# Gated linear attention block followed by gated causal convolution block

A Trainium2 kernel in Tile, and a series of changes to it. Each change is traced through the code, then its result is given.

The kernel projects 512 prompt and 64 sample tokens through weight blocks split into high and low float32r parts, using three matmul products per pair and sum-and-difference block schemes. Projected q, k and r blocks, except the last three r blocks of head 3, go to the DRAM buffer `pd` and v parts to `vd`. A loop over four heads then builds decay factors, scores, outputs and states, while calls of `tile` keep the remaining projections running on TensorE. SBUF and PSUM tiles share slots by tag, with one to three slots per tag in the head loop's pool `gp`, and semaphores generated from the traced reads and writes order the engines. A normalised, gated convolution stage and a last projection follow, with residual additions.

## The inputs

The reference program's inputs, by name, type and shape:

~~~text
x_prompt: float32 [1, 512, 2048]
x_sample: float32 [1, 64, 2048]
state_gla: float32 [1, 1, 4, 256, 512]
state_conv: float32 [1, 1, 30, 2048]
norm_g: float32 [2, 2048]
final_norm_g: float32 [2048]
gla_w_in: float32 [1, 2048, 6160]
gla_w_a2: float32 [1, 16, 1024]
gla_b_a: float32 [1, 1024]
gla_norm_g: float32 [1, 2048]
gla_w_out: float32 [1, 2048, 2048]
conv_w_in: float32 [1, 2048, 6144]
conv_b_in: float32 [1, 6144]
conv_w: float32 [1, 31, 2048]
conv_b: float32 [1, 2048]
conv_ln_g: float32 [1, 2048]
conv_ln_b: float32 [1, 2048]
conv_w_out: float32 [1, 2048, 2048]
~~~

## The kernel

This version passes the check below. Parts that the changes do not touch are left out, as marked.

~~~python
from contextlib import nullcontext
import numpy as np
import concourse.bacc as _bacc
import concourse.bass as bass
import concourse.mybir as mybir
from concourse.bass_utils import run_bass_kernel_spmd
from concourse.masks import make_identity
from concourse.tile import TileContext
F32 = mybir.dt.float32
F32R = mybir.dt.float32r
AF = mybir.ActivationFunctionType
ALU = mybir.AluOpType
PSUM = bass.MemoryType.PSUM
P = 128
D = 2048
KT = 16
TP = 512
TS = 64
T = TP + TS
HT = T // 2
H = 4
DKH = 256
DVH = 512
RANK = 16
EPS = 1e-6
PRIO = 400
WARM = 9
SQ_EARLY = 4
SIDE = 7
ZB = 8
Z_AFTER = (7,)
GN = 16.0
W = 31
PAD = 30
UX = PAD + TP + PAD + TS
CW = UX - PAD
S_OFF = PAD + TP + PAD
PC_G0, PC_G1, PC_GF, PC_BA, PC_GN = 0, 16, 32, 48, 56
PC_BIN, PC_CB, PC_LG, PC_LB, PC_CW = 72, 120, 136, 152, 168
PC_A = PC_CW
PC_ST = PC_CW + 16 * W
PC_N = PC_ST + 16 * PAD
def emit(nc, tc, x, wg, wa1, wa2, wgo, wc, wco, par, s0, y, sp_out, ss_out, cv_out):
# ... lines 44 to 50 left out
    def v2(ap):
        return ap.rearrange("p (h t) -> p h t", h=2)
    def pm(ps):
        return ps[:, :, :HT]
    pools = []
    def pool(name, bufs=1, **kw):
        cm = tc.tile_pool(name=name, bufs=bufs, **kw)
        p = cm.__enter__()
        pools.append(cm)
        return p
# ... lines 61 to 67 left out
    def psum_pool(key, name, bufs):
        psum[key] = tc.tile_pool(name=name, bufs=bufs, space=PSUM)
        return psum[key].__enter__()
    def psum_close(*keys):
        for key in keys:
            psum.pop(key).__exit__(None, None, None)
# ... lines 74 to 77 left out
    pr = cp.tile([P, PC_N], F32, name="pr")
    ident = cp.tile([P, P], F32, name="ident")
    onesr = cp.tile([P, P], F32R, name="onesr")
    ones = onesr.bitcast(F32)
    eps = cp.tile([P, 1], F32, name="eps")
    nc.vector.memset(eps, EPS)
    def col(base, i=0):
        return pr[:, base + i : base + i + 1]
    def tmp(name, w=T, dt=F32):
        return s2.tile([P, w], dt, tag="s2", name=name)
# ... lines 88 to 92 left out
    def load_raw(src, half, name, p=None, tag="raw"):
        raw = (p or wraw).tile([P, 8, P], F32, tag=tag, name=name)
        state["dma"] = nc.sync.dma_start(raw, src[:, half * 8 : half * 8 + 8, :])
        return raw
    def to_unit(i, raw, w=8, src=None):
        hi = whl.tile([P, 8, P], F32R, tag="whi", name=f"whi{i}")
        lo = whl.tile([P, 8, P], F32R, tag="wlo", name=f"wlo{i}")
        with tc.high_priority(offset=PRIO):
            nc.scalar.activation(hi[:, :w, :], raw, AF.Copy)
            if src is None:
                nc.vector.tensor_tensor(lo[:, :w, :], raw, hi[:, :w, :].bitcast(F32), ALU.subtract)
            else:
                nc.scalar.activation(lo, raw, AF.Copy, scale=-1.0)
                nc.gpsimd.dma_start(lo, src, accum_op=ALU.add)
        ready[i] = (hi, lo)
    def plain_chunk(i, src, half):
# ... lines 109 to 111 left out
        raw = wraw.tile([P, 8, P], F32, tag="raw", name=f"raw{i}")
        hi = whl.tile([P, 8, P], F32R, tag="whi", name=f"whi{i}")
        lo = whl.tile([P, 8, P], F32R, tag="wlo", name=f"wlo{i}")
# ... lines 115 to 121 left out
    def plan_pair(w1, w2):
        d = {}
        def diff(out, a, b):
            with tc.high_priority(offset=PRIO):
                nc.vector.tensor_tensor(out, a, b, ALU.subtract)
        def u0(i):
            d["r1"] = load_raw(w1, 0, f"raw{i}")
            to_unit(i, d["r1"])
        def u1(i):
            r1 = d["r1"]
            d["r2"] = r2 = load_raw(w2, 0, f"rawx{i}", wx["p"], "rawx")
            t2 = wx["p"].tile([P, 4, P], F32, tag="t2", name=f"t2_{i}")
            diff(r1[:, :4, :], r2[:, :4, :], r1[:, :4, :])
            diff(t2, r2[:, 4:, :], r1[:, :4, :])
            diff(r1[:, 4:, :], r1[:, 4:, :], t2)
            to_unit(i, t2, w=4)
        def u2(i):
            r2 = d["r2"]
            diff(r2[:, :4, :], r2[:, 4:, :], r2[:, :4, :])
            to_unit(i, r2)
# ... lines 142 to 145 left out
        def diff(out, a, b):
            with tc.high_priority(offset=PRIO):
                nc.vector.tensor_tensor(out, a, b, ALU.subtract)
        def u0(i):
            d["r1"] = load_raw(w1, 0, f"raw{i}", sp, ra)
            to_unit(i, d["r1"], src=w1[:, :8, :])
        def u1(i):
            d["r2"] = load_raw(w2, 0, f"raw{i}")
            diff(d["r1"], d["r2"], d["r1"])
            to_unit(i, d["r1"])
        def u2(i):
            d["r3"] = load_raw(w2, 1, f"raw{i}", sp, "r3")
            diff(d["r2"], d["r3"], d["r2"])
            diff(d["r1"], d["r3"], d["r1"])
            to_unit(i, d["r1"])
        def u4(i):
            d["r4"] = load_raw(w1, 1, f"raw{i}")
            to_unit(i, d["r4"], src=w1[:, 8:, :])
        def u5(i):
            diff(d["r1"], d["r4"], d["r1"])
            to_unit(i, d["r1"])
        chunks.extend([u0, u1, u2, lambda i: to_unit(i, d["r2"]), u4, u5,
                       lambda i: to_unit(i, d["r3"], src=w2[:, 8:, :])])
    def ensure(n):
        while state["n"] < min(n, len(chunks), state["cap"]):
            i = state["n"]
            state["n"] += 1
            chunks[i](i)
# ... lines 174 to 186 left out
    def mm_chunk(ps, ci, half):
        hi, lo = ready.pop(ci)
        for kk in range(8):
            mm_k(ps, hi, lo, kk, half * 8 + kk)
    def new_slot(k, name):
        a = slot.tile([P, T], F32R, tag=f"ah{k}", name=f"{name}h{k}")
        b = slot.tile([P, T], F32R, tag=f"al{k}", name=f"{name}l{k}")
        return a, b
    LEAD = 4
    rot = {"n": 0}
    def bank(name):
        return psb.tile([P, 512], F32, tag="bank", name=name)[:, :HT]
    def main_tile(name):
        rot["n"] += 1
        if pool_s[0] is not None and rot["n"] % 3 == 0:
            return [pool_s[0].tile([P, 512], F32, tag="main", bufs=2, name=f"{name}_{j}")[:, :HT] for j in range(2)]
        return [bank(f"{name}_{j}") for j in range(2)]
    def run_groups(groups, evac, base):
        ci = base
        for g in groups:
            pst = [main_tile(f"ps{ci}_{b}") for b in range(len(g))]
            for half in range(2):
                for bi in range(len(g)):
                    ensure(ci + LEAD)
                    mm_chunk(pst[bi], ci, half)
                    ci += 1
                    if half == 1:
                        evac(g[bi], pst[bi])
    def plan(groups, srcf):
        for g in groups:
            for half in range(2):
                for b in g:
                    chunks.append(lambda i, w=srcf(b), half=half: plain_chunk(i, w, half))
    ops = {}
    def make_ops(src1, src2, name, engs, plain=False):
        tags = {"A11": 0, "S2": 2, "S3": 4, "S1": 6}
        ops.clear()
        def put(n, h, src):
            t = []
            for part in "hl":
                if n in tags:
                    t.append(slot.tile([P, T], F32R, tag=f"a{part}{tags[n] + h}", name=f"{name}{n}{part}{h}"))
                else:
                    tag = "S4" if n == "A21" else n
                    t.append(wx[tag].tile([P, T], F32R, tag=f"{tag}{part}{h}", name=f"{name}{n}{part}{h}"))
            t = [a.rearrange("p (k t) -> p k t", k=2) for a in t]
            ops.setdefault(n, [None, None])[h] = t
            nc.scalar.activation(t[0], src, AF.Copy)
            nc.vector.tensor_tensor(t[1], src, t[0].bitcast(F32), ALU.subtract)
        a = [(v[:, :, :HT], w[:, :, :HT], v[:, :, HT:], w[:, :, HT:])
             for v, w in ((src1(h), src2(h)) for h in range(2))]
        def sums(h):
            a11, a12, a21, a22 = a[h]
            sub = engs[h].tensor_tensor
            sub(a22, a21, a22, ALU.add)
            sub(a21, a11, a21, ALU.subtract)
            sub(a11, a22, a11, ALU.subtract)
            sub(a12, a12, a11, ALU.subtract)
            for n, src in (("S2", a11), ("S3", a21), ("S1", a22), ("S4", a12)):
                put(n, h, src)
# ... lines 247 to 254 left out
    def prod(dst, n, unit, o, start, stop):
        hi, lo = unit
        for k in range(4):
            a, b = (x[:, k % 2, :] for x in ops[n][k // 2])
            for i, (w, v) in enumerate(((hi, a), (hi, b), (lo, a))):
                nc.tensor.matmul(dst, w[:, o + k, :], v, start=start and k == 0 and i == 0,
                                 stop=stop and k == 3 and i == 2, skip_group_check=True)
    def plain8(dst, unit, start, stop, js=(0, 1)):
        hi, lo = unit
        for k in range(8):
            for i, (w, v) in enumerate(((hi, ah[8 + k]), (hi, al[8 + k]), (lo, ah[8 + k]))):
                for j in js:
                    nc.tensor.matmul(dst[j], w[:, k, :], v[:, j * HT : (j + 1) * HT],
                                     start=start[j] and k == 0 and i == 0, stop=stop[j] and k == 7 and i == 2,
                                     skip_group_check=True)
    def run_pair(c, f1, f2, addend, evac):
        c11, c21, c12 = (bank(f"c{n}_{f1}") for n in ("11", "21", "12"))
        pb = pool_s[0].tile([P, 512], F32, tag="main", bufs=2, name=f"cb_{f1}")[:, :HT]
# ... lines 273 to 302 left out
    def operand(n, k):
        if n in sums8:
            return [sums8[n][k // 2][:, part, k % 2, :] for part in range(2)]
        j = 0 if n in ("A11", "A12") else 1
        k += 8 if n in ("A12", "A22") else 0
        return [a[k][:, j * HT : (j + 1) * HT] for a in (ah, al)]
    def prod8(dst, n, unit, first):
        hi, lo = unit
        for k in range(8):
            a, b = operand(n, k)
            for i, (w, v) in enumerate(((hi, a), (hi, b), (lo, a))):
                nc.tensor.matmul(dst, w[:, k, :], v, start=first and k == 0 and i == 0,
                                 stop=k == 7 and i == 2, skip_group_check=True)
    def run_full(c, f1, f2, func, done, middle=None):
        c11, c12, c21 = (bank(f"d{n}_{f1}") for n in ("11", "12", "21"))
        pb = pool_s[0].tile([P, 512], F32, tag="main", bufs=2, name=f"db_{f1}")[:, :HT]
        sh = tmp(f"sh{f1}", HT)
        t1, t2 = tmp(f"ta{f1}"), tmp(f"tb{f1}")
        w = t2[:, HT:]
        def step(i, dst, n, first):
            ensure(c + i + LEAD)
            prod8(dst, n, ready.pop(c + i), first)
        add = nc.vector.tensor_tensor
        step(0, c11, "A11", True)
        nc.scalar.activation(sh, c11, AF.Copy)
        step(1, c12, "S1", True)
        if middle:
            middle()
        step(2, pb, "S2", True)
        add(sh, sh, pb, ALU.add)
        step(3, c21, "S3", True)
        add(w, sh, c21, ALU.add)
        add(w, w, c12, ALU.add)
# ... lines 336 to 347 left out
    def run_plain(c, f1, f2, addend, evac):
# ... lines 349 to 351 left out
        for n in range(2):
            hi, lo = ready.pop(c + n)
            for k in range(8):
                for i, (w, p) in enumerate(((hi, 0), (hi, 1), (lo, 0))):
                    for j in range(2):
                        a = ops[f"A{j + 1}{k // 4 + 1}"][k % 4 // 2][p][:, k % 2, :]
                        nc.tensor.matmul(pst[n][j], w[:, k, :], a, start=k == 0 and i == 0, stop=False,
                                         skip_group_check=True)
            ensure(c + 5 + n)
        for n in range(2):
            plain8(pst[n], ready.pop(c + 2 + n), (False, False), (True, True))
            ensure(c + 7 + n)
            evac((f1, f2)[n], pst[n], add[n])
    def col_sums(dst, sqs, c0, c1):
        mms = []
        for sq in sqs:
            if isinstance(sq, tuple):
                mms += [(onesr, sq[0]), (onesr, sq[1])]
            else:
                mms.append((ones, sq))
        for i, (w, sq) in enumerate(mms):
            nc.tensor.matmul(dst, w, sq[:, c0:c1], start=(i == 0), stop=(i == len(mms) - 1))
    def parts(src, name):
        hi, lo = tmp(f"{name}h", dt=F32R), tmp(f"{name}l", dt=F32R)
        nc.scalar.activation(hi, src, AF.Copy)
        nc.vector.tensor_tensor(lo, src, hi.bitcast(F32), ALU.subtract)
        return hi, lo
    def rstd_from(sqs, n, name, c0=0, c1=T):
        w = c1 - c0
        v = tmp(f"v_{name}", w)
        yv = stat.tile([P, w], F32, tag="rs", name=f"rs_{name}", bufs=2)
        t = tmp(f"t_{name}", w)
        mt = pool_a[0].tile([P, 2, 512], F32, tag="acc", name=f"m_{name}") if pool_s[0] is None else None
        for j in range(w // HT):
            if mt is None:
                m = pool_s[0].tile([P, 512], F32, tag="ms", bufs=2, name=f"m_{name}{j}")
            else:
                m = mt[:, j, :]
            js = slice(j * HT, (j + 1) * HT)
            col_sums(m[:, :HT], sqs, c0 + j * HT, c0 + (j + 1) * HT)
            nc.scalar.activation(t[:, js], m[:, :HT], AF.Ln, bias=eps, scale=1.0 / n)
            nc.vector.tensor_scalar(v[:, js], m[:, :HT], 1.0 / n, EPS, ALU.mult, ALU.add)
        nc.scalar.activation(yv, t, AF.Exp, scale=-0.5)
        nc.vector.tensor_tensor(t, yv, yv, ALU.mult)
        nc.vector.scalar_tensor_tensor(t, t, -0.5, v, ALU.mult, ALU.mult)
        nc.vector.scalar_tensor_tensor(yv, t, 1.5, yv, ALU.add, ALU.mult)
        return yv
    def blk(h, n, i):
        return 12 * h + {"q": 0, "k": 2, "v": 4, "r": 8}[n] + i
# ... lines 401 to 436 left out
    def last_u0(i, f):
        raw = load_raw(wco[f], 0, f"raw{i}")
        to_unit(i, raw)
        dt = (wraw if f == 15 else wx["p"]).tile([P, 8, P], F32R, tag="raw" if f == 15 else "rawx", name=f"d{f}")
        with tc.high_priority(offset=PRIO):
            nc.vector.tensor_tensor(raw[:, :4, :], raw[:, 4:, :], raw[:, :4, :], ALU.subtract)
            nc.scalar.activation(dt[:, :4, :], raw[:, :4, :], AF.Copy)
            nc.vector.tensor_tensor(dt[:, 4:, :], raw[:, :4, :], dt[:, :4, :].bitcast(F32), ALU.subtract)
        last_d[f] = (dt[:, :4, :], dt[:, 4:, :])
# ... lines 446 to 448 left out
    def page(i, shape, name, dt=F32):
        return sp.tile(shape, dt, tag=i if isinstance(i, str) else f"pg{i}", name=name)
    xq = {2 * h + 8 * b: page(i, [P, 2, T], f"xq{2 * h + 8 * b}")
          for h, (p0, p1) in enumerate(((0, 3), (1, 4), (2, 5), ("rb", "r3"))) for b, i in enumerate((p0, p1))}
    def xk(k, n=1):
        return xq[k - k % 2][:, k % 2 : k % 2 + n, :]
    def load_x(k, n):
        nc.sync.dma_start(xk(k, n), x[:, k : k + n, :])
    a1r = s2.tile([P, KT, RANK], F32, tag="s2", name="a1r")
# ... lines 458 to 470 left out
    ensure(4)
    group1 = state["dma"].ins
    make_identity(nc, ident)
    nc.vector.memset(ones, 1.0)
    warm = px.tile([P, 512], F32, tag="ms", bufs=2, name="warm")
    for _ in range(WARM):
        nc.tensor.matmul(warm[:, :P], ones, ones, start=True, stop=True)
    a1w = [page(6 + n, [P, 8, 96], f"a1w{n}", F32R) for n in range(2)]
    for half, aw in enumerate(a1w):
# ... lines 480 to 483 left out
    ssq = stat.tile([P, T], F32, tag="ssq", name="ssq0")
    def scaled_split(k, src, g, name):
        h, l = new_slot(k, name)
        ins = nc.scalar.activation(h, src, AF.Identity, scale=g)
        nc.vector.scalar_tensor_tensor(l, src, g, h.bitcast(F32), ALU.mult, ALU.subtract)
        ah[k], al[k] = h, l
        return ins
    def split(k, src, name):
        h, l = new_slot(k, name)
        nc.scalar.activation(h, src, AF.Copy)
        nc.vector.tensor_tensor(l, src, h.bitcast(F32), ALU.subtract)
        ah[k], al[k] = h, l
    def add_sq(acc, src, first, name, eng=nc.gpsimd):
        if first:
            nc.scalar.activation(acc, src, AF.Square)
        else:
            q = tmp(f"sq_{name}")
            nc.scalar.activation(q, src, AF.Square)
            eng.tensor_tensor(acc, acc, q, ALU.add)
    psA = main_tile("psA")
    ps0 = [main_tile(f"ps0_{b}") for b in range(2)]
    for k in range(KT):
        split15 = scaled_split(k, xk(k)[:, 0, :], col(PC_G0, k), "x").ins
    for half in range(2):
        for k in range(8 * half, 8 * half + 8):
            for a in (ah[k], al[k]):
                for j in range(2):
                    nc.tensor.matmul(psA[j][:96], a1w[half][:, k % 8, :], a[:, j * HT : (j + 1) * HT],
                                     start=(k == 0 and a is ah[k]), stop=(k == KT - 1 and a is al[k]))
        for b in range(2):
            mm_chunk(ps0[b], 2 * half + b, half)
# ... lines 515 to 521 left out
    a3f = s2.tile([96, T], F32, tag="s2", name="a3f")
# ... lines 523 to 545 left out
    def evac_scaled(ps, dst):
        for j in range(2):
            js = slice(j * HT, (j + 1) * HT)
            nc.vector.tensor_tensor(dst[:, js], ps[j], rstd0[:, js], ALU.mult)
    def evac_copy(ps, dst, func=AF.Copy):
        for j in range(2):
            nc.scalar.activation(dst[:, j * HT : (j + 1) * HT], ps[j], func)
# ... lines 553 to 555 left out
    def to_pd(evac):
        def f(b, ps):
            t = tmp(f"p{b}")
            evac(ps, t)
            nc.sync.dma_start(pd[b], t)
        return f
    state["cap"] = base_o + 1
    run_groups(gla_first[1:2], to_pd(evac_scaled), 4)
    for k in range(KT):
        xn = xk(k)[:, 0, :]
        nc.vector.scalar_tensor_tensor(xn, xn, col(PC_G0, k), rstd0, ALU.mult, ALU.mult)
        if k < 8 and k % 2:
            nc.sync.dma_start(xnd[k // 2], xk(k - 1, 2)[:, :, HT:])
        split(k, xn, "n")
# ... lines 570 to 585 left out
    def second_half(k, src):
        h, l = ah[k][:, HT:], al[k][:, HT:]
        nc.scalar.activation(h, src, AF.Copy)
        nc.vector.tensor_tensor(l, src, h.bitcast(F32), ALU.subtract)
    run_groups(gla_first[2:], to_pd(evac_copy), 10)
    for k in range(8):
        second_half(k, xa[k // 2][3][:, k % 2, :])
    def restore():
        for h in range(4):
            t = tmp(f"a21_{h}").rearrange("p (k t) -> p k t", k=2)
            nc.sync.dma_start(t, xnd[h])
            for k in range(2):
                second_half(2 * h + k, t[:, k, :])
    def psum_split(hi, lo, ps):
        nc.scalar.activation(hi, ps, AF.Copy)
        nc.vector.tensor_tensor(lo, ps, hi.bitcast(F32), ALU.subtract)
    def to_tok(src, dst, sample, name):
        pt = px.tile([P, 512], F32, tag="ms", bufs=2, name=f"pt{name}")
        for i in range(4):
            ins = nc.tensor.transpose(pt[:, i * P : (i + 1) * P], src[:, i * P : (i + 1) * P], ident).ins
        psum_split(dst[0], dst[1], pt.rearrange("p (i c) -> p i c", i=4))
        pt = px.tile([P, 512], F32, tag="ms", bufs=2, name=f"pu{name}")
        nc.tensor.transpose(pt[:TS, :P], src[:, TP:T], ident)
        psum_split(sample[0], sample[1], pt[:TS, :P])
        return ins
    def to_dram(b, t):
        nc.sync.dma_start(pd[b], t)
    def v_done(b, t):
        h, vt = b // 12, b % 12 - 4
        vs = [s2.tile([P, 4, P], F32R, tag="s2", name=f"v{b}_{n}") for n in range(2)]
        us = sp.tile([P, 2, P], F32R, tag="vs", name=f"vs{b}", bufs=2)
        to_tok(t, vs, (us[:TS, 0], us[:TS, 1]), f"v{b}")
        for n, u in enumerate(vs):
            dst = vd[h, n][:, :, vt * P : (vt + 1) * P]
            nc.sync.dma_start(dst[:, :4, :], u.bitcast(F32))
            nc.sync.dma_start(dst[:TS, 4, :], us[:TS, n].bitcast(F32))
    for i, (b, n) in enumerate(gla_pairs):
        run_full(base_p + 7 * i, b, b + 1, AF.Silu if n == "r" else AF.Copy, v_done if n == "v" else to_dram,
                 restore if i == len(gla_pairs) - 1 else None)
    sums8.clear()
    pools.pop().__exit__(None, None, None)
    big = pool("big", 1)
    gp = pool("gp")
    def load(b):
        t = tmp(f"ld{b}")
        nc.sync.dma_start(t, pd[b])
        return t
    hd = {}
    def decay(h):
# ... lines 635 to 638 left out
        c2 = gp.tile([P, 2, T], F32, tag="qk", name=f"c2_{h}", bufs=3)
        eq = gp.tile([P, 2, T], F32, tag="qk", name=f"eq{h}", bufs=3)
        for dt in range(2):
            f = 2 * h + dt
            for j in range(2):
                pz = px.tile([P, 512], F32, tag="ms", bufs=2, name=f"pz{f}_{j}")
                nc.tensor.matmul(pz[:, :HT], w2[:96, dt * P : (dt + 1) * P], a3[:96, j * HT : (j + 1) * HT],
                                 start=True, stop=True)
                nc.vector.tensor_scalar(eq[:, dt, j * HT : (j + 1) * HT], pz[:, :HT], col(PC_BA, f), -1.0,
                                        ALU.add, ALU.mult)
        nc.scalar.activation(c2, eq, AF.Abs)
        nc.scalar.activation(c2, c2, AF.Exp, scale=-1.0)
        nc.scalar.activation(c2, c2, AF.Ln, bias=1.0)
        nc.vector.scalar_tensor_tensor(eq, eq, 0.0, c2, ALU.max, ALU.add)
        for dt in range(2):
            for i in range(5):
                n = P if i < 4 else TS
                ts = slice(i * P, i * P + n)
                nc.vector.tensor_tensor_scan(c2[:, dt, ts], ones[:, :n], eq[:, dt, ts], 0.0, ALU.mult, ALU.add)
        sm = gp.tile([P, 2, 13], F32, tag="sm", name=f"sm{h}")
        ke = gp.tile([P, 2, 11], F32, tag="ke", name=f"ke{h}", bufs=2)
        km, ee = ke[:, :, :5], ke[:, :, 5:]
        r = sm[:, :, 0:4]
        tt = sm[:, :, 4:8]
        m = sm[:, :, 8:13]
        nc.vector.tensor_copy(r, c2[:, :, 63:TP:P])
        nc.vector.tensor_copy(tt, c2[:, :, 127:TP:P])
        for i in (2, 1, 0):
            nc.vector.tensor_tensor(tt[:, :, i : i + 1], tt[:, :, i : i + 1], tt[:, :, i + 1 : i + 2], ALU.add)
        nc.vector.tensor_tensor(m[:, :, 0:4], r, tt, ALU.subtract)
        nc.vector.tensor_scalar(m[:, :, 4:5], c2[:, :, T - 1 : T], -1.0, None, ALU.mult)
        nc.scalar.activation(km, m, AF.Exp, scale=1.0 / GN)
        o = 0
        for i in range(3):
            nc.vector.tensor_tensor(ee[:, :, o : o + 3 - i], m[:, :, i + 1 : 4],
                                    m[:, :, i : i + 1].broadcast_to([P, 2, 3 - i]), ALU.subtract)
            o += 3 - i
        nc.scalar.activation(ee, ee, AF.Exp, scale=-1.0 / GN)
        for dt in range(2):
            cv = c2[:, dt, :TP].rearrange("p (i t) -> p i t", i=4)
            nc.vector.tensor_tensor(cv, cv, r[:, dt, :].unsqueeze(2).broadcast_to([P, 4, P]), ALU.subtract)
        nc.scalar.activation(eq, c2, AF.Exp, scale=-1.0 / GN)
        nc.scalar.activation(c2, c2, AF.Exp, scale=1.0 / GN)
        d.update(eq=eq, ek=c2, km=km, ee=ee)
    def qk(h, name, dt):
        t = load(blk(h, name, dt))
        e = hd[h]["eq" if name == "q" else "ek"][:, dt, :]
        nc.vector.scalar_tensor_tensor(e, t, DKH ** -0.5 if name == "q" else 1.0, e, ALU.mult, ALU.mult)
    def causal(ap, n):
        nc.gpsimd.affine_select(out=ap, in_=ap, compare_op=ALU.is_ge, fill=0.0, base=0,
                                pattern=[[1, n]], channel_multiplier=-1)
    def products(a, b):
        return ((a[0], b[0]), (a[0], b[1]), (a[1], b[0]))
    OFFS = [0, 512, 896, 1152, 1280]
    def attention(h):
        d = hd[h]
        q, k = d["eq"], d["ek"]
        att = [gp.tile([P, 1344], F32R, tag=f"at{n}", name=f"at{n}{h}") for n in ("hi", "lo")]
        eo = 0
        first = None
        for i in range(5):
            n = TP - i * P if i < 4 else TS
            w = min(n, P)
            pa = px.tile([P, 512], F32, tag="ms", bufs=2, name=f"pa{h}_{i}")
            for dt in range(2):
                ins = nc.tensor.matmul(pa[:w, :w], k[:, dt, i * P : i * P + w], q[:, dt, i * P : i * P + w],
                                 start=(dt == 0), stop=(dt == 1)).ins
                first = first or ins
            if i < 3:
                for dt in range(2):
                    qs = tmp(f"qs{h}_{i}{dt}")
                    nc.vector.tensor_tensor(
                        qs[:, : n - P].rearrange("p (j t) -> p j t", t=P),
                        q[:, dt, (i + 1) * P : TP].rearrange("p (j t) -> p j t", t=P),
                        d["ee"][:, dt, eo : eo + 3 - i].unsqueeze(2).broadcast_to([P, 3 - i, P]), ALU.mult)
                    nc.tensor.matmul(pa[:, P:n], k[:, dt, i * P : (i + 1) * P], qs[:, : n - P],
                                     start=(dt == 0), stop=(dt == 1))
                eo += 3 - i
            o = OFFS[i]
            psum_split(att[0][:w, o : o + n], att[1][:w, o : o + n], pa[:w, :n])
            for t in att:
                causal(t[:w, o : o + w], w)
        d["qs"] = gp.tile([P, 2, TS], F32, tag="qs", name=f"qsm{h}")
        nc.vector.tensor_copy(d["qs"], q[:, :, TP:])
        d["att"] = att
        kd = [gp.tile([P, 5, DKH], F32R, tag=f"kd{n}", name=f"kd{n}{h}") for n in ("hi", "lo")]
        for dt in range(2):
            kt = tmp(f"kd{h}{dt}")
            for i in range(5):
                n = P if i < 4 else TS
                nc.scalar.activation(kt[:, i * P : i * P + n], k[:, dt, i * P : i * P + n], AF.Copy,
                                     scale=d["km"][:, dt, i : i + 1])
            js = slice(dt * P, (dt + 1) * P)
            ins = to_tok(kt, [t[:, :4, js] for t in kd], [t[:TS, 4, js] for t in kd], f"kd{h}{dt}")
        d["kd"] = kd
        return first, ins
    def output(h):
        d = hd[h]
        q, att, v = d["qs"], d["att"], d["v"]
        d["s0"] = s0t = gp.tile([P, 2, DVH], F32, tag="s0", name=f"s0_{h}")
        nc.sync.dma_start(s0t, s0[:, 2 * h : 2 * h + 2, :])
        ob = big.tile([P, 4, T], F32, tag="big", name=f"o{h}")
        sq = stat.tile([P, T], F32, tag="ssq", name=f"osq{h}")
        pairs = products(v, att)
        for vt in range(4):
            vc = slice(vt * P, vt * P + P)
            po = px.tile([P, 512], F32, tag="ms", bufs=2, name=f"po{h}{vt}")
            for i in range(4):
                for n, (a, b) in enumerate(pairs):
                    nc.tensor.matmul(po[:, i * P : TP], a[:, i, vc], b[:, OFFS[i] : OFFS[i] + TP - i * P],
                                     start=(i == 0 and n == 0), stop=(i == 3 and n == 2), skip_group_check=True)
            nc.scalar.activation(ob[:, vt, :TP], po, AF.Copy)
            po = px.tile([P, 512], F32, tag="ms", bufs=2, name=f"pq{h}{vt}")
            for dt in range(2):
                nc.tensor.matmul(po[:, :TS], s0t[:, dt, vt * P : (vt + 1) * P], q[:, dt, :],
                                 start=(dt == 0), stop=False)
            for n, (a, b) in enumerate(pairs):
                nc.tensor.matmul(po[:, :TS], a[:TS, 4, vc], b[:TS, 1280:1344], start=False, stop=(n == 2))
            nc.vector.tensor_copy(ob[:, vt, TP:T], po[:, :TS])
            add_sq(sq, ob[:, vt, :], vt == 0, f"o{h}{vt}")
        d.update(o=ob, sq=sq)
    def norm(h):
        ob, sq = hd[h]["o"], hd[h]["sq"]
        rs = rstd_from([parts(sq, f"sso{h}")], float(DVH), f"o{h}")
        for vt in range(4):
            nc.vector.scalar_tensor_tensor(ob[:, vt, :], ob[:, vt, :], col(PC_GN, 4 * h + vt), rs,
                                           ALU.mult, ALU.mult)
    def states(h):
        d = hd[h]
        km, v, s0t = d["km"], d["v"], d["s0"]
        pairs = products(d["kd"], v)
        for dt in range(2):
            dc = slice(dt * P, (dt + 1) * P)
            for sample in range(2):
                ps = px.tile([P, 512], F32, tag="ms", bufs=2, name=f"pS{h}{dt}{sample}")
                tiles = [(4, TS)] if sample else [(i, P) for i in range(4)]
                for m, (i, r) in enumerate(tiles):
                    for n, (a, b) in enumerate(pairs):
                        nc.tensor.matmul(ps, a[:r, i, dc], b[:r, i, :], start=(m == 0 and n == 0),
                                         stop=(m == len(tiles) - 1 and n == 2))
                if sample:
                    nc.vector.scalar_tensor_tensor(s0t[:, dt, :], s0t[:, dt, :], km[:, dt, 4:5], ps,
                                                   ALU.mult, ALU.add)
                    nc.sync.dma_start(ss_out[:, 2 * h + dt, :], s0t[:, dt, :])
                else:
                    so = tmp(f"so{h}{dt}")
                    nc.scalar.activation(so[:, :DVH], ps, AF.Copy)
                    nc.sync.dma_start(sp_out[:, 2 * h + dt, :], so[:, :DVH])
    def rblk(h, vt, ps=None):
        if ps is None:
            t = load(blk(h, "r", vt))
        else:
            t = tmp(f"r{h}{vt}")
            evac_copy(ps, t, AF.Silu)
        ob = hd[h]["o"]
        (nc.vector if h == 3 else nc.gpsimd).tensor_tensor(ob[:, vt, :], ob[:, vt, :], t, ALU.mult)
        if h < 3:
            nc.sync.dma_start(spill[4 * h + vt], ob[:, vt, :])
    def start_head(h):
        hd[h] = {}
        decay(h)
    def scores(h):
        for n in "qk":
            for dt in range(2):
                qk(h, n, dt)
    def values(h):
        hd[h]["v"] = v = [gp.tile([P, 5, DVH], F32R, tag=f"v{n}", name=f"v{n}{h}") for n in ("hi", "lo")]
        for n in range(2):
            nc.gpsimd.dma_start(v[n][:, :4, :], vd[h, n][:, :4, :])
            nc.gpsimd.dma_start(v[n][:TS, 4, :], vd[h, n][:TS, 4, :])
    def gates(h):
        for vt in range(4 if h < 3 else 1):
            rblk(h, vt)
    def heads_evac(b, ps):
        if b > blk(3, "r", 0):
            rblk(3, b - blk(3, "r", 0), ps)
            return
        for j in range(2):
            t = gp.tile([P, HT], F32, tag="ev", name=f"p{b}_{j}", bufs=2)
            nc.scalar.activation(t, ps[j], AF.Silu if b >= blk(2, "r", 0) else AF.Copy)
            nc.sync.dma_start(pd[b][:, j * HT : (j + 1) * HT], t)
    def tile(i, ins=None):
        with tc.issue_after(ins) if ins is not None else nullcontext():
            run_groups(gla_last[i : i + 1], heads_evac, base_l + 2 * i)
    start_head(0)
    scores(0)
    tile(0)
    values(0)
    for h in range(H):
        scored, turned = attention(h)
        if h:
            gates(h - 1)
        if h < 3:
            start_head(h + 1)
        if h == 0:
            tile(1)
        tile(2 * h + 2, scored)
        output(h)
        if h < 3:
            scores(h + 1)
        states(h)
        norm(h)
        if h < 3:
            tile(2 * h + 3, turned)
            values(h + 1)
    gates(3)
    tile(9, turned)
    pools.pop().__exit__(None, None, None)
    big3 = pool("big3", 1)
    def big_tile(g, name):
        if g == 0:
            return big.tile([P, 4, T], F32, tag="big", name=name)
        return big3.tile([P, 4, T], F32, tag=f"big{g}", name=name)
    def pair_pools():
        wx["p"] = pool("sxw")
        wx["A12"] = pool("sxa")
        wx["A22"] = wx["S4"] = pool("sxb")
        state["cap"] = 1 << 30
    def close_pair_pools(cap):
        state["cap"] = cap
        for _ in range(3):
            pools.pop().__exit__(None, None, None)
    pair_pools()
    ug = []
# ... lines 863 to 868 left out
    sums = make_ops(lambda h: ug[0][:, 2 * h : 2 * h + 2, :], lambda h: ug[1][:, 2 * h : 2 * h + 2, :], "u",
                    (nc.vector, nc.vector), True)
    for k in range(8, 12):
        split(k, ug[2][:, k - 8, :], "u")
# ... lines 873 to 875 left out
    ssq1 = stat.tile([P, T], F32, tag="ssq", name="ssq1")
    def go_addend(f):
        xr = tmp(f"xr{f}")
        nc.sync.dma_start(xr, x[:, f, :])
        return xr
    def go_evac(f, ps, xr):
        if f % 4 == 0 and f:
            x1b[f // 4] = big_tile(f // 4, f"x1_{f}")
        d = x1b[f // 4][:, f % 4, :]
        for j in range(2):
            js = slice(j * HT, (j + 1) * HT)
            nc.vector.tensor_tensor(d[:, js], ps[j], xr[:, js], ALU.add)
        nc.sync.dma_start(x1d[f], d)
        add_sq(ssq1, d, f == 0, f"x1{f}")
# ... lines 890 to 902 left out
    pa_ = psum_pool("a", "psa", 2)
    pool_s[0] = None
    pool_a[0] = pa_
    cst = lp.tile([P, 16, 2 * PAD], F32, tag="cst", name="cst")
    cb = {}
    csum = stat.tile([P, T], F32, tag="ssq", name="csum")
# ... lines 909 to 912 left out
    def evac1(ps, dst):
        with tc.high_priority(offset=PRIO):
            for j in range(2):
                js = slice(j * HT, (j + 1) * HT)
                ins = nc.vector.tensor_tensor(dst[:, js], ps[j], rstd1[:, js], ALU.mult).ins
        return ins
    def conv(f):
        half = CW // 2
        u = ux[f]
        acc = pa_.tile([P, 2, 512], F32, tag="acc", name=f"acc{f}")
# ... lines 923 to 926 left out
        def v3(ap):
            return ap.rearrange("p (h t) -> p h t", h=2)
        def cw(w):
            return col(PC_CW, f * W + w)
        nc.scalar.activation(a, v3(u[:, :CW]), AF.Identity, bias=col(PC_CB, f), scale=cw(0))
        side = None
        for w in range(1, 1 + SIDE):
            t = lp.tile([P, CW], F32, tag="side" if w == 1 else "prod", name=f"sd{f}_{w}")
            nc.scalar.activation(t, u[:, w : w + CW], AF.Copy, scale=cw(w))
            if side is None:
                side = t
            else:
                nc.gpsimd.tensor_tensor(side, side, t, ALU.add)
        for w in range(1 + SIDE, W - 1):
            nc.vector.scalar_tensor_tensor(a, v3(u[:, w : w + CW]), cw(w), a, ALU.mult, ALU.add)
            if w == W - 6 and SIDE:
                nc.vector.tensor_tensor(a, a, v3(side), ALU.add)
        w = W - 1
        for lo, hi, o in ((0, half, 0), (half, TP, half), (S_OFF - PAD, CW, TP)):
            b, p0 = (0, lo) if hi <= half else (1, lo - half)
            nc.vector.scalar_tensor_tensor(c[:, o : o + hi - lo], u[:, w + lo : w + hi], cw(w),
# ... lines 948 to 952 left out
    def conv_evac(b, ps):
        f = b % 16
        if b < 16:
            u = lp.tile([P, UX], F32, tag="ux", name=f"ux{f}", bufs=3)
            ux[f] = u
            nc.gpsimd.memset(u[:, :PAD], 0.0)
            nc.scalar.activation(u[:, PAD + TP : S_OFF], pr[:, PC_ST + f * PAD : PC_ST + (f + 1) * PAD], AF.Copy)
            g = sg.pop(f)
            with tc.high_priority(offset=PRIO):
                for j in range(2):
                    nc.vector.tensor_tensor(ps[j], ps[j], rstd1[:, j * HT : (j + 1) * HT], ALU.mult)
                for j, lo, hi, o in ((0, 0, HT, PAD), (1, HT, TP, PAD + HT), (1, TP, T, S_OFF)):
                    nc.vector.scalar_tensor_tensor(u[:, o : o + hi - lo], ps[j][:, lo - j * HT : hi - j * HT],
                                                   col(PC_BIN, f), g[:, lo:hi], ALU.add, ALU.mult)
            nc.scalar.activation(cst[:, f, :PAD], u[:, TP : TP + PAD], AF.Copy)
            nc.scalar.activation(cst[:, f, PAD:], u[:, UX - PAD :], AF.Copy)
            conv(f)
# ... lines 970 to 976 left out
        else:
            t = lz.tile([P, T], F32, tag="z", name=f"z{f}", bufs=ZB)
            ins = evac1(ps, t)
            nc.scalar.activation(t, t, AF.Silu, bias=col(PC_BIN, 32 + f))
            zt[f] = t
            if b == cin[cin.index(15) + 3]:
                with tc.issue_after(ins):
                    centre(2, 16)
                layernorm()
                for g in sorted(zt):
                    finish(g)
            elif "rs" in ln:
                with tc.issue_after(ins):
                    finish(f)
    def centre(f0, f1):
        if f0 == 0:
            nc.sync.dma_start(cv_out, cst)
            ln["mean"] = mean = stat.tile([P, T], F32, tag="rs", name="mean", bufs=2)
            m = pa_.tile([P, 2, 512], F32, tag="acc", name="mean_ps")
            cs = parts(csum, "csum")
            for j in range(2):
                col_sums(m[:, j, :HT], [cs], j * HT, (j + 1) * HT)
            nc.vector.tensor_scalar(v2(mean), pm(m), 1.0 / D, None, ALU.mult)
        for f in range(f0, f1):
            c = cb[f // 4][:, f % 4, :]
            nc.vector.tensor_tensor(c, c, ln["mean"], ALU.subtract)
    def layernorm():
        sq = [stat.tile([P, T], F32, tag="ssq", name="csq0"), tmp("csq1")]
        for f in range(16):
            add_sq(sq[f % 2], cb[f // 4][:, f % 4, :], f < 2, f"c{f}", nc.vector if f % 2 else nc.gpsimd)
        nc.vector.tensor_tensor(sq[0], sq[0], sq[1], ALU.add)
        ln["rs"] = rstd_from([parts(sq[0], "ssc")], float(D), "c")
    def finish(f):
        c = cb[f // 4][:, f % 4, :]
        nc.vector.tensor_tensor(c, c, ln["rs"], ALU.mult)
        nc.scalar.activation(c, c, AF.Silu, bias=col(PC_LB, f), scale=col(PC_LG, f))
        nc.gpsimd.tensor_tensor(c, zt.pop(f), c, ALU.mult)
    run_groups(conv_groups, conv_evac, base_c)
    psum_close("a")
    pool_s[0] = psum_pool("e", "pse2", 1)
    pools.pop().__exit__(None, None, None)
    pools.pop().__exit__(None, None, None)
    pair_pools()
    sums = make_ops(lambda h: cb[0][:, 2 * h : 2 * h + 2, :], lambda h: cb[1][:, 2 * h : 2 * h + 2, :], "y",
                    (nc.vector, nc.gpsimd), True)
    for f in range(8, 16):
        split(f, cb[f // 4][:, f % 4, :], "y")
    ssq2 = stat.tile([P, T], F32, tag="ssq", name="ssq2")
    x2 = {}
    def x1_tile(f):
        xr = tmp(f"x1r{f}")
        nc.sync.dma_start(xr, x1d[f])
        return xr
    def x2_tile(f):
        if f % 4 == 0:
            x2[f // 4] = big_tile(f // 4, f"x2_{f}")
        return x2[f // 4][:, f % 4, :]
    def co_evac(f, ps, xr):
        d = x2_tile(f)
        for j in range(2):
            js = slice(j * HT, (j + 1) * HT)
            nc.vector.tensor_tensor(d[:, js], ps[j], xr[:, js], ALU.add)
        add_sq(ssq2, d, f == 0, f"x2{f}")
        nc.scalar.activation(d, d, AF.Copy, scale=col(PC_GF, f))
# ... lines 1041 to 1046 left out
    def finish_half(j):
        hs = slice(j * HT, (j + 1) * HT)
        rs2 = rstd_from([ssq2, last[1][3]], float(D), f"x2{j}", j * HT, (j + 1) * HT)
        for f in range(16):
            d = x2[f // 4][:, f % 4, hs]
            eng = nc.gpsimd if j == 0 and f % 4 == 3 else nc.vector
            eng.tensor_tensor(d, d, rs2, ALU.mult)
            if f % 2:
                nc.sync.dma_start(y[:, f - 1 : f + 1, hs], x2[f // 4][:, f % 4 - 1 : f % 4 + 1, hs])
    for j in range(2):
        hs = slice(j * HT, (j + 1) * HT)
        for n, (d, xr, ps, sq) in enumerate(last):
            c = ps[j]
            u, pf = ready[base_t + 2 * n], ready[base_t + 2 * n + 1]
            prod(c, ("A11", "S1")[j], u, 0, True, False)
            if j:
                prod(c, "A22", last_d[14 + n], 0, False, False)
            else:
                prod(c, "A12", u, 4, False, False)
            if (j, n) == (1, 0):
                finish_half(0)
            plain8((c, c), pf, (False, False), (True, True), (j,))
            with tc.high_priority(offset=PRIO):
                nc.vector.tensor_tensor(d[:, hs], ps[j], xr[:, hs], ALU.add)
# ... lines 1071 to 1076 left out
    while pools:
        pools.pop().__exit__(None, None, None)
def build():
    nc = _bacc.Bacc("TRN2", target_bir_lowering=False, num_devices=1)
    def inp(name, shape):
        return nc.dram_tensor(name, shape, F32, kind="ExternalInput").ap()
    def out(name, shape):
        return nc.dram_tensor(name, shape, F32, kind="ExternalOutput").ap()
# ... lines 1085 to 1098 left out
    ]
    with TileContext(nc, schedule_with_timeline_sim=True) as tc:
        emit(nc, tc, *args)
    return nc
def _blocks(w):
    k, n = w.shape
    return np.ascontiguousarray(w.reshape(KT, P, n // P, P).transpose(2, 1, 0, 3))
def _cols(v):
    return v.reshape(-1, P).T
# ... lines 1108 to 1144 left out
~~~

## The check

Each version is built for the chip and then run in the instruction-level simulator with its race detector on. The run must end, and the outputs must be finite and agree with the reference within bounds. A version can fail by a data race (a PSUM bank conflict among them), a semaphore race, a deadlock, NaN or inf, wrong values, a read of memory that it has not written, or a refusal by the build. The simulator fills memory that was never written with NaN and refuses most reads of bytes that still belong to an earlier tile. Tile gives a tile its slot at its first write; tiles of one tag take their slots in the order in which the code first writes them, while other ready work may be reordered; a deadlock over slots is found when the kernel is built.

## Change 1, to the kernel above

~~~diff
--- before.py
+++ after.py
@@ -602,12 +602,11 @@
     def to_tok(src, dst, sample, name):
         pt = px.tile([P, 512], F32, tag="ms", bufs=2, name=f"pt{name}")
         for i in range(4):
-            ins = nc.tensor.transpose(pt[:, i * P : (i + 1) * P], src[:, i * P : (i + 1) * P], ident).ins
+            nc.tensor.transpose(pt[:, i * P : (i + 1) * P], src[:, i * P : (i + 1) * P], ident)
         psum_split(dst[0], dst[1], pt.rearrange("p (i c) -> p i c", i=4))
         pt = px.tile([P, 512], F32, tag="ms", bufs=2, name=f"pu{name}")
         nc.tensor.transpose(pt[:TS, :P], src[:, TP:T], ident)
         psum_split(sample[0], sample[1], pt[:TS, :P])
-        return ins
     def to_dram(b, t):
         nc.sync.dma_start(pd[b], t)
     def v_done(b, t):
@@ -729,9 +728,9 @@
                 nc.scalar.activation(kt[:, i * P : i * P + n], k[:, dt, i * P : i * P + n], AF.Copy,
                                      scale=d["km"][:, dt, i : i + 1])
             js = slice(dt * P, (dt + 1) * P)
-            ins = to_tok(kt, [t[:, :4, js] for t in kd], [t[:TS, 4, js] for t in kd], f"kd{h}{dt}")
+            to_tok(kt, [t[:, :4, js] for t in kd], [t[:TS, 4, js] for t in kd], f"kd{h}{dt}")
         d["kd"] = kd
-        return first, ins
+        return first
     def output(h):
         d = hd[h]
         q, att, v = d["qs"], d["att"], d["v"]
@@ -740,13 +739,16 @@
         ob = big.tile([P, 4, T], F32, tag="big", name=f"o{h}")
         sq = stat.tile([P, T], F32, tag="ssq", name=f"osq{h}")
         pairs = products(v, att)
+        first = None
         for vt in range(4):
             vc = slice(vt * P, vt * P + P)
             po = px.tile([P, 512], F32, tag="ms", bufs=2, name=f"po{h}{vt}")
             for i in range(4):
                 for n, (a, b) in enumerate(pairs):
-                    nc.tensor.matmul(po[:, i * P : TP], a[:, i, vc], b[:, OFFS[i] : OFFS[i] + TP - i * P],
-                                     start=(i == 0 and n == 0), stop=(i == 3 and n == 2), skip_group_check=True)
+                    ins = nc.tensor.matmul(po[:, i * P : TP], a[:, i, vc], b[:, OFFS[i] : OFFS[i] + TP - i * P],
+                                           start=(i == 0 and n == 0), stop=(i == 3 and n == 2),
+                                           skip_group_check=True).ins
+                    first = first or ins
             nc.scalar.activation(ob[:, vt, :TP], po, AF.Copy)
             po = px.tile([P, 512], F32, tag="ms", bufs=2, name=f"pq{h}{vt}")
             for dt in range(2):
@@ -757,6 +759,7 @@
             nc.vector.tensor_copy(ob[:, vt, TP:T], po[:, :TS])
             add_sq(sq, ob[:, vt, :], vt == 0, f"o{h}{vt}")
         d.update(o=ob, sq=sq)
+        return first
     def norm(h):
         ob, sq = hd[h]["o"], hd[h]["sq"]
         rs = rstd_from([parts(sq, f"sso{h}")], float(DVH), f"o{h}")
@@ -801,6 +804,7 @@
         for n in "qk":
             for dt in range(2):
                 qk(h, n, dt)
+        return attention(h)
     def values(h):
         hd[h]["v"] = v = [gp.tile([P, 5, DVH], F32R, tag=f"v{n}", name=f"v{n}{h}") for n in ("hi", "lo")]
         for n in range(2):
@@ -821,28 +825,23 @@
         with tc.issue_after(ins) if ins is not None else nullcontext():
             run_groups(gla_last[i : i + 1], heads_evac, base_l + 2 * i)
     start_head(0)
-    scores(0)
     tile(0)
     values(0)
     for h in range(H):
-        scored, turned = attention(h)
-        if h:
-            gates(h - 1)
+        pa = scores(h)
         if h < 3:
             start_head(h + 1)
         if h == 0:
             tile(1)
-        tile(2 * h + 2, scored)
-        output(h)
+        tile(2 * h + 2, pa)
+        po = output(h)
+        norm(h)
+        states(h)
+        gates(h)
         if h < 3:
-            scores(h + 1)
-        states(h)
-        norm(h)
-        if h < 3:
-            tile(2 * h + 3, turned)
             values(h + 1)
-    gates(3)
-    tile(9, turned)
+            tile(2 * h + 3, po)
+    tile(9, po)
     pools.pop().__exit__(None, None, None)
     big3 = pool("big3", 1)
     def big_tile(g, name):
~~~

The change makes `scores` end by calling `attention`, makes `output` return its first matmul for `issue_after`, and places `norm`, `states` and `gates` of a head straight after its `output`. Two things are to be checked: whether the three "qk" slots are released in time for `start_head(h + 1)`, and whether every `pd` block that `gates(h)` loads has been stored by an earlier `tile` call.

Tag "qk" has `bufs=3`, and each `decay` fills two of its tiles, `eq` and `c2` (kept as `ek`). `attention(h)` now closes `scores(h)` and reads both for the last time: the `kt` activations read `k`, and `nc.vector.tensor_copy(d["qs"], q[:, :, TP:])` copies the sample queries out. `start_head(h + 1)` stands behind it, so one idle slot and the slots freed by earlier lines hold its two tiles.

`gates(2)` loads blocks 32 to 35 and `gates(3)` loads block 44. In the kernel above `tile(7)` and `tile(8)` stand behind `scores(3)`, so only these gates still read what they store; a block above 44 needs `hd[3]["o"]`, which leaves it to `tile(9)`. There `tile(8)` follows `gates(2)`, so it stores 44, and `tile(7)` stores one of 32 to 35.

In the change, trip h = 2 runs `gates(h)` before `tile(2 * h + 3, po)`, which is `tile(7)`. One `load` reads a block that nothing has stored, and the store can only be ordered behind that read. The whole block arrives as NaN.

Verdict: it produces NaN or inf.

Result: the version produced NaN or inf.

~~~text
NonfiniteError: pd_59 has 73728 nan elements, 100%
~~~

## Change 2, to the kernel above

~~~diff
--- before.py
+++ after.py
@@ -607,7 +607,6 @@
         pt = px.tile([P, 512], F32, tag="ms", bufs=2, name=f"pu{name}")
         nc.tensor.transpose(pt[:TS, :P], src[:, TP:T], ident)
         psum_split(sample[0], sample[1], pt[:TS, :P])
-        return ins
     def to_dram(b, t):
         nc.sync.dma_start(pd[b], t)
     def v_done(b, t):
@@ -655,9 +654,9 @@
                 n = P if i < 4 else TS
                 ts = slice(i * P, i * P + n)
                 nc.vector.tensor_tensor_scan(c2[:, dt, ts], ones[:, :n], eq[:, dt, ts], 0.0, ALU.mult, ALU.add)
-        sm = gp.tile([P, 2, 13], F32, tag="sm", name=f"sm{h}")
-        ke = gp.tile([P, 2, 11], F32, tag="ke", name=f"ke{h}", bufs=2)
-        km, ee = ke[:, :, :5], ke[:, :, 5:]
+        sm = gp.tile([P, 2, 16], F32, tag="sm", name=f"sm{h}", bufs=2)
+        km = gp.tile([P, 2, 5], F32, tag="km", name=f"km{h}", bufs=2)
+        ee = gp.tile([P, 2, 6], F32, tag="ee", name=f"ee{h}", bufs=2)
         r = sm[:, :, 0:4]
         tt = sm[:, :, 4:8]
         m = sm[:, :, 8:13]
@@ -718,8 +717,6 @@
             psum_split(att[0][:w, o : o + n], att[1][:w, o : o + n], pa[:w, :n])
             for t in att:
                 causal(t[:w, o : o + w], w)
-        d["qs"] = gp.tile([P, 2, TS], F32, tag="qs", name=f"qsm{h}")
-        nc.vector.tensor_copy(d["qs"], q[:, :, TP:])
         d["att"] = att
         kd = [gp.tile([P, 5, DKH], F32R, tag=f"kd{n}", name=f"kd{n}{h}") for n in ("hi", "lo")]
         for dt in range(2):
@@ -729,34 +726,38 @@
                 nc.scalar.activation(kt[:, i * P : i * P + n], k[:, dt, i * P : i * P + n], AF.Copy,
                                      scale=d["km"][:, dt, i : i + 1])
             js = slice(dt * P, (dt + 1) * P)
-            ins = to_tok(kt, [t[:, :4, js] for t in kd], [t[:TS, 4, js] for t in kd], f"kd{h}{dt}")
+            to_tok(kt, [t[:, :4, js] for t in kd], [t[:TS, 4, js] for t in kd], f"kd{h}{dt}")
         d["kd"] = kd
-        return first, ins
+        return first
     def output(h):
         d = hd[h]
-        q, att, v = d["qs"], d["att"], d["v"]
+        q, att, v = d["eq"], d["att"], d["v"]
         d["s0"] = s0t = gp.tile([P, 2, DVH], F32, tag="s0", name=f"s0_{h}")
         nc.sync.dma_start(s0t, s0[:, 2 * h : 2 * h + 2, :])
         ob = big.tile([P, 4, T], F32, tag="big", name=f"o{h}")
         sq = stat.tile([P, T], F32, tag="ssq", name=f"osq{h}")
         pairs = products(v, att)
+        first = None
         for vt in range(4):
             vc = slice(vt * P, vt * P + P)
             po = px.tile([P, 512], F32, tag="ms", bufs=2, name=f"po{h}{vt}")
             for i in range(4):
                 for n, (a, b) in enumerate(pairs):
-                    nc.tensor.matmul(po[:, i * P : TP], a[:, i, vc], b[:, OFFS[i] : OFFS[i] + TP - i * P],
-                                     start=(i == 0 and n == 0), stop=(i == 3 and n == 2), skip_group_check=True)
+                    ins = nc.tensor.matmul(po[:, i * P : TP], a[:, i, vc], b[:, OFFS[i] : OFFS[i] + TP - i * P],
+                                           start=(i == 0 and n == 0), stop=(i == 3 and n == 2),
+                                           skip_group_check=True).ins
+                    first = first or ins
             nc.scalar.activation(ob[:, vt, :TP], po, AF.Copy)
             po = px.tile([P, 512], F32, tag="ms", bufs=2, name=f"pq{h}{vt}")
             for dt in range(2):
-                nc.tensor.matmul(po[:, :TS], s0t[:, dt, vt * P : (vt + 1) * P], q[:, dt, :],
+                nc.tensor.matmul(po[:, :TS], s0t[:, dt, vt * P : (vt + 1) * P], q[:, dt, TP:T],
                                  start=(dt == 0), stop=False)
             for n, (a, b) in enumerate(pairs):
                 nc.tensor.matmul(po[:, :TS], a[:TS, 4, vc], b[:TS, 1280:1344], start=False, stop=(n == 2))
             nc.vector.tensor_copy(ob[:, vt, TP:T], po[:, :TS])
             add_sq(sq, ob[:, vt, :], vt == 0, f"o{h}{vt}")
         d.update(o=ob, sq=sq)
+        return first
     def norm(h):
         ob, sq = hd[h]["o"], hd[h]["sq"]
         rs = rstd_from([parts(sq, f"sso{h}")], float(DVH), f"o{h}")
@@ -801,6 +802,7 @@
         for n in "qk":
             for dt in range(2):
                 qk(h, n, dt)
+        return attention(h)
     def values(h):
         hd[h]["v"] = v = [gp.tile([P, 5, DVH], F32R, tag=f"v{n}", name=f"v{n}{h}") for n in ("hi", "lo")]
         for n in range(2):
@@ -821,28 +823,26 @@
         with tc.issue_after(ins) if ins is not None else nullcontext():
             run_groups(gla_last[i : i + 1], heads_evac, base_l + 2 * i)
     start_head(0)
-    scores(0)
     tile(0)
     values(0)
     for h in range(H):
-        scored, turned = attention(h)
+        pa = scores(h)
         if h:
+            norm(h - 1)
             gates(h - 1)
         if h < 3:
             start_head(h + 1)
         if h == 0:
             tile(1)
-        tile(2 * h + 2, scored)
-        output(h)
+        tile(2 * h + 2, pa)
+        po = output(h)
+        states(h)
         if h < 3:
-            scores(h + 1)
-        states(h)
-        norm(h)
-        if h < 3:
-            tile(2 * h + 3, turned)
             values(h + 1)
+            tile(2 * h + 3, po)
+    norm(3)
     gates(3)
-    tile(9, turned)
+    tile(9, po)
     pools.pop().__exit__(None, None, None)
     big3 = pool("big3", 1)
     def big_tile(g, name):
~~~

The change reads the sample queries from `d["eq"]` instead of a `qs` copy, splits `ke` into `km` and `ee`, and moves `scores`, `attention` and `norm` within the head loop. Two things are to be checked: whether `eq` of head h keeps its "qk" slot until `output(h)` while `start_head(h + 1)` still gets two, and whether `norm(h - 1)` and `gates(h - 1)` finish with `ob` before `output(h)` writes its own.

Tag "qk" has three slots. Inside trip h, `scores(h)` ends with `attention(h)`, whose `kt` activations are the last readers of `ek`. The last readers of head h - 1's `eq` are the eight sample matmuls of `output(h - 1)`, one trip earlier. Both stand before `start_head(h + 1)`, so its two tiles take those two slots, and head h's `eq` keeps the third until `q[:, dt, TP:T]` is read: 1 + 2 = 3. No release waits for a later line. `km` has two slots; head h's is read until `states(h)`, and head h + 2's is written one trip later.

Pool "big" has one buffer. `output(h)` first writes its `ob` at `nc.scalar.activation(ob[:, vt, :TP], po, AF.Copy)`. The accesses left to the previous `ob` are the four multiplies of `norm(h - 1)` and the four multiplies and `spill` stores of `gates(h - 1)`, all earlier in trip h. `gates(h - 1)` still stands between `tile(2h + 1)` and `tile(2h + 2)`, so the same `pd` blocks are stored. Head 3 is finished by `norm(3)`, `gates(3)` and `tile(9, po)`.

Verdict: it passes the check.

Result: the version passed the check.

## Change 3, to the kernel above

~~~diff
--- before.py
+++ after.py
@@ -801,6 +801,7 @@
         for n in "qk":
             for dt in range(2):
                 qk(h, n, dt)
+        return attention(h)
     def values(h):
         hd[h]["v"] = v = [gp.tile([P, 5, DVH], F32R, tag=f"v{n}", name=f"v{n}{h}") for n in ("hi", "lo")]
         for n in range(2):
~~~

The change makes `scores(h)` end by calling `attention(h)` and returning its result, while the head loop and its own `attention(h)` call stay as they are. Two things are to be checked: whether running `attention` twice on one head leaves `att`, `qs` and `kd` with the same values, and whether `kd` of head h can be released before the `attention(h + 1)` inside `scores(h + 1)` writes its tile.

`attention` reads `eq`, `ek`, `km` and `ee` and writes only its own tiles. The in-place writer is `qk`, which runs once for each `n` and `dt` of a head, because `scores` is still called once per head. A second `attention` therefore computes the same `att`, `qs` and `kd`. When two calls for one head follow each other, the first set has no reader after its own call and gives its slots back.

Tags "kdhi" and "kdlo" have one slot each in `gp`. In trip h = 0 the order is `output(0)`, `scores(1)`, `states(0)`. `attention(1)` now sits inside `scores(1)`, yet `states(0)` is the reader of head 0's `kd`. The first `psum_split` into head 1's `kd` must wait for `states(0)`.

Tag "ms" has `bufs=2`. For dt = 0, `to_tok` fills both slots with its two `pt` tiles, and each is freed only by its `psum_split` into that waiting `kd`. Next in code order come the dt = 1 `pt` and then the `ps` of `states(0)`, with zero slots free. So `states(0)` waits for "ms", "ms" waits for `kd`, and `kd` waits for `states(0)`.

Verdict: it deadlocks.

Result: the version deadlocked.

~~~text
DeadlockException: Deadlock detected!
Tile s0_1_6276 (needed by I-6277, InstDMACopy from kernel.py::739) is waiting for a slot of tag 's0' of pool 'gp' (bufs=1); all of that tag's slots are held by s0_0_5603.
Tile vhi1_5993 (needed by I-5995, InstDMACopy from kernel.py::808) is waiting for a slot of tag 'vhi' of pool 'gp' (bufs=1); all of that tag's slots are held by vhi0_5218.
Tile vlo1_5994 (needed by I-5997, InstDMACopy from kernel.py::808) is waiting for a slot of tag 'vlo' of pool 'gp' (bufs=1); all of that tag's slots are held by vlo0_5219.
Tile kdhi1_5770 (needed by I-5783, InstActivation from kernel.py::600) is waiting for a slot of tag 'kdhi' of pool 'gp' (bufs=1); all of that tag's slots are held by kdhi0_5281.
[cut]
~~~

## Change 4, on top of change 2

This one passes the check and is taken as given; a later change starts from it.

~~~diff
--- before.py
+++ after.py
@@ -602,7 +602,7 @@
     def to_tok(src, dst, sample, name):
         pt = px.tile([P, 512], F32, tag="ms", bufs=2, name=f"pt{name}")
         for i in range(4):
-            ins = nc.tensor.transpose(pt[:, i * P : (i + 1) * P], src[:, i * P : (i + 1) * P], ident).ins
+            nc.tensor.transpose(pt[:, i * P : (i + 1) * P], src[:, i * P : (i + 1) * P], ident)
         psum_split(dst[0], dst[1], pt.rearrange("p (i c) -> p i c", i=4))
         pt = px.tile([P, 512], F32, tag="ms", bufs=2, name=f"pu{name}")
         nc.tensor.transpose(pt[:TS, :P], src[:, TP:T], ident)
~~~

## Change 5, on top of change 2

~~~diff
--- before.py
+++ after.py
@@ -654,9 +654,9 @@
                 n = P if i < 4 else TS
                 ts = slice(i * P, i * P + n)
                 nc.vector.tensor_tensor_scan(c2[:, dt, ts], ones[:, :n], eq[:, dt, ts], 0.0, ALU.mult, ALU.add)
-        sm = gp.tile([P, 2, 16], F32, tag="sm", name=f"sm{h}", bufs=2)
-        km = gp.tile([P, 2, 5], F32, tag="km", name=f"km{h}", bufs=2)
-        ee = gp.tile([P, 2, 6], F32, tag="ee", name=f"ee{h}", bufs=2)
+        sm = gp.tile([P, 2, 13], F32, tag="sm", name=f"sm{h}")
+        ke = gp.tile([P, 2, 11], F32, tag="ke", name=f"ke{h}", bufs=2)
+        km, ee = ke[:, :, :5], ke[:, :, 5:]
         r = sm[:, :, 0:4]
         tt = sm[:, :, 4:8]
         m = sm[:, :, 8:13]
@@ -717,6 +717,8 @@
             psum_split(att[0][:w, o : o + n], att[1][:w, o : o + n], pa[:w, :n])
             for t in att:
                 causal(t[:w, o : o + w], w)
+        d["qs"] = gp.tile([P, 2, TS], F32, tag="qs", name=f"qsm{h}")
+        nc.vector.tensor_copy(d["qs"], q[:, :, TP:])
         d["att"] = att
         kd = [gp.tile([P, 5, DKH], F32R, tag=f"kd{n}", name=f"kd{n}{h}") for n in ("hi", "lo")]
         for dt in range(2):
@@ -731,7 +733,7 @@
         return first
     def output(h):
         d = hd[h]
-        q, att, v = d["eq"], d["att"], d["v"]
+        q, att, v = d["qs"], d["att"], d["v"]
         d["s0"] = s0t = gp.tile([P, 2, DVH], F32, tag="s0", name=f"s0_{h}")
         nc.sync.dma_start(s0t, s0[:, 2 * h : 2 * h + 2, :])
         ob = big.tile([P, 4, T], F32, tag="big", name=f"o{h}")
@@ -750,7 +752,7 @@
             nc.scalar.activation(ob[:, vt, :TP], po, AF.Copy)
             po = px.tile([P, 512], F32, tag="ms", bufs=2, name=f"pq{h}{vt}")
             for dt in range(2):
-                nc.tensor.matmul(po[:, :TS], s0t[:, dt, vt * P : (vt + 1) * P], q[:, dt, TP:T],
+                nc.tensor.matmul(po[:, :TS], s0t[:, dt, vt * P : (vt + 1) * P], q[:, dt, :],
                                  start=(dt == 0), stop=False)
             for n, (a, b) in enumerate(pairs):
                 nc.tensor.matmul(po[:, :TS], a[:TS, 4, vc], b[:TS, 1280:1344], start=False, stop=(n == 2))
@@ -827,21 +829,18 @@
     values(0)
     for h in range(H):
         pa = scores(h)
-        if h:
-            norm(h - 1)
-            gates(h - 1)
         if h < 3:
             start_head(h + 1)
         if h == 0:
             tile(1)
         tile(2 * h + 2, pa)
         po = output(h)
+        norm(h)
         states(h)
         if h < 3:
+            tile(2 * h + 3, po)
             values(h + 1)
-            tile(2 * h + 3, po)
-    norm(3)
-    gates(3)
+        gates(h)
     tile(9, po)
     pools.pop().__exit__(None, None, None)
     big3 = pool("big3", 1)
~~~

The change restores the joint `ke` tile, the single `sm` buffer and the `qs` copy, runs `norm(h)` straight after `output(h)`, and puts `gates(h)` last in each iteration, after `tile(2 * h + 3, po)` and `values(h + 1)`. Two things are to be checked: whether the `pd` blocks that `gates(h)` loads are stored by then, and whether `qs` of head h is consumed before `attention(h + 1)` rewrites its slot.

For h < 3, `gates(h)` loads blocks 12h + 8 to 12h + 11; `gates(3)` loads only 44. The r blocks of heads 0 and 1 lie below 32, where `heads_evac` applies `AF.Copy`, so their `AF.Silu` form is made before the loop. In the version it starts from, which passes, `gates(2)` runs with tiles 0 to 7 issued and `gates(3)` with tiles 0 to 8. Here `gates(2)` closes trip 2 behind `tile(7)`, and `gates(3)` follows `tile(8)` in trip 3, so the same stores precede each load.

Tag "qs" has one slot, written in `attention(h)` by `nc.vector.tensor_copy(d["qs"], q[:, :, TP:])`. Its readers are 4 × 2 = 8 matmuls in `output(h)`. `attention(h + 1)` runs at the head of the next trip, so all eight reads stand before the rewrite.

`sm` is used only inside `decay`, so one slot is enough. `ke` has two: `km` of head h is read until `states(h)`, and head h + 2's `ke` is written in trip h + 1. `gates(h)` also finishes with the single "big" slot before `output(h + 1)`.

Verdict: it passes the check.

Result: the version passed the check.

## Change 6, on top of change 4

~~~diff
--- before.py
+++ after.py
@@ -823,6 +823,7 @@
         with tc.issue_after(ins) if ins is not None else nullcontext():
             run_groups(gla_last[i : i + 1], heads_evac, base_l + 2 * i)
     start_head(0)
+    scores(0)
     tile(0)
     values(0)
     for h in range(H):
~~~

The change adds a `scores(0)` call after `start_head(0)` and before `tile(0)`, while the loop still calls `scores(h)` for every head. Two things are to be checked: whether the "athi", "atlo", "kdhi" and "kdlo" tiles of the first `attention(0)` release their slots to the second, and whether `eq` and `ek` of head 0 hold exactly one factor of the loaded q and k when `attention` and `output` last read them.

Tags "athi", "atlo", "kdhi" and "kdlo" have one slot each in `gp`. The first `attention(0)` touches its tiles with `psum_split`, and `att` also with `causal`. The second call rebinds `d["att"]` and `d["kd"]`, so no later line reads the first set. Every access to it stands before the second call's first write, and the slots are released without a circle.

`start_head(0)` runs once, so `eq` and `ek` of head 0 are one pair of tiles. `qk` ends with `nc.vector.scalar_tensor_tensor(e, t, DKH ** -0.5 if name == "q" else 1.0, e, ALU.mult, ALU.mult)`, where `e` is both input and output. With `DKH` = 256 the added call leaves `eq` = q · decay / 16 and `ek` = k / decay.

Trip h = 0 calls `scores(0)` again and loads the same blocks. Now `eq` = q² · decay / 256 and `ek` = k² / decay. The second `attention(0)` builds `att` and `kd` from these, `output(0)` reads its sample queries from the same `eq`, and `states(0)` writes k² sums to `sp_out` and `ss_out`. `norm(0)` applies one factor per token and one gain per channel and cannot undo an elementwise square. The results are finite and wrong.

Verdict: it gives wrong values.

Result: the version gave wrong values.

~~~text
output 0 (1, 512, 2048): relative error 7.937e-01 (under 2e-2 is asked for); farthest at (0, 162, 1627): -7.755061149597168 for 3.9932191371917725
output 1 (1, 64, 2048): relative error 7.629e-01 (under 2e-2 is asked for); farthest at (0, 29, 893): -5.038146018981934 for 6.539140701293945
output 2 (1, 1, 4, 256, 512): relative error 9.766e-01 (under 2e-2 is asked for); farthest at (0, 0, 0, 169, 271): -36.8620719909668 for 13.798664093017578
output 3 (1, 1, 30, 2048): relative error 7.243e-01 (under 2e-2 is asked for); farthest at (0, 0, 21, 209): -2.6894888877868652 for -0.409045934677124
output 4 (1, 1, 4, 256, 512): relative error 9.950e-01 (under 2e-2 is asked for); farthest at (0, 0, 0, 139, 127): 36.73837661743164 for -8.032421112060547
[cut]
~~~
